# A change to a kernel

A Trainium2 kernel in raw Bass. Each change is traced through the code before it is run; then its result is given, and at the end why.

## The inputs

From the reference program:

~~~python
D_MODEL = 1024
BATCH = 1
SEQ = 512
DEPTH = 1
D_CONV = 1024
CONV_K = 31
D_RNN = 1280
LRU_HEADS = 16
LRU_BLOCK = D_RNN // LRU_HEADS
LRU_CONV_K = 4
LRU_C = 8.0
D_FF = ((int(math.ceil(8 * D_MODEL / 3)) + 255) // 256) * 256
IN_SPLITS = (2 * D_CONV, D_RNN, D_RNN, D_MODEL, D_MODEL)
D_IN = sum(IN_SPLITS)
EPS = 1e-6
D_FF_2 = 2816
N_MOD = 9
GLA_HEADS = 4
GLA_DK = D_MODEL // 2
GLA_DV = D_MODEL
GLA_HK = GLA_DK // GLA_HEADS
GLA_HV = GLA_DV // GLA_HEADS
GLA_RANK = 16
GLA_TAU = 16.0
GLA_CHUNK = 64
FOX_HEADS = 16
FOX_HD = D_MODEL // FOX_HEADS
FOX_W = FOX_HEADS * FOX_HD
Q_BLOCK = 128
SPLITS = (GLA_DK, GLA_DK, GLA_DV, GLA_RANK, GLA_DV, FOX_W, FOX_W, FOX_W, FOX_HEADS, D_MODEL, D_MODEL)
IN_COLS = 2 * GLA_DK + 2 * GLA_DV + GLA_RANK + 3 * FOX_W + FOX_HEADS + 2 * D_MODEL
_drawn_inputs = setup_inputs
def setup_inputs(seed=0):
    out = dict(first_inputs(seed))
    for name, value in second_inputs(seed + 1).items():
        if name != "x":
            out[name + "_2"] = value
    return out
def setup_inputs(seed=0):
    import zlib
    import numpy as np
    out = dict(_drawn_inputs(seed))
    spreads = {}
    factors = {'norm1_g': 4.742,
     'b_in': 2.683,
     'conv_dw_b': 10.443,
     'conv_ln_g': 28.54,
     'conv_ln_b': 29.64,
     'conv_b_out': 20.989,
     'lru_conv_b': 3.307,
     'lru_ba': 29.467,
     'lru_bx': 25.29,
     'norm2_g': 11.569,
     'norm_f_g': 2.668,
     'g_post_2': 3.064,
     'b_a_2': 4.912,
     'b_f_2': 52.408,
     'g_gla_2': 64.879,
     'w_pb_2': 4.3}
    for name, (base, spread) in spreads.items():
        noise = np.random.default_rng([zlib.crc32(name.encode()), seed]).standard_normal(out[name].shape)
        drawn = base * np.exp(spread * noise) if base else spread * noise
        out[name] = __import__('jax').numpy.asarray(drawn.astype(out[name].dtype))
    for name, factor in factors.items():
        out[name] = (out[name] * factor).astype(out[name].dtype)
    return out
~~~

## The kernel

This version passes the check below. Parts that the changes do not touch are left out, as marked.

~~~python
from contextlib import ExitStack
import concourse.bass as bass
from concourse import mybir
F32 = mybir.dt.float32
F32R = mybir.dt.float32r
I32 = mybir.dt.int32
U8 = mybir.dt.uint8
ACT = mybir.ActivationFunctionType
ALU = mybir.AluOpType
AX_X = mybir.AxisListType.X
ds = bass.ds
P = 128
T = 512
D = 1024
KD = D // P
# ... lines 16 to 20 left out
FA, FB = 12, 10
# ... lines 22 to 24 left out
FOX_HEADS, FOX_HD = 16, 64
TAU = 16.0
UNITS = 4 * FOX_HEADS
# ... lines 28 to 32 left out
def make_plan():
# ... lines 34 to 37 left out
    order += [("qka", 16, 8), ("low", 2, 0), ("va", 16, 8), ("rv", 64, 32), ("qkb", 32, 16),
              ("pa", 16, 8), ("pb", 16, 8), ("wout", 16, 8)] + ffn(3)
# ... lines 40 to 55 left out
COLS = {}
# ... lines 57 to 65 left out
FILL_B = {}
_b = 0
for _n, _c in [("xb", 10), ("yb", 10), ("mix", 8), ("ffn1a", FA), ("ffn1b", FB), ("ffn2a", FA), ("ffn2b", FB), ("oa", 8),
               ("merged", 8), ("ffn3a", FA), ("ffn3b", FB)]:
    FILL_B[_n] = _b
# ... lines 71 to 82 left out
def build(nc, stream, ada, xT, cols_d, consts_d, masks_d, wa2_d, out, spill_ga, spill_gb, spill_rv):
    ctx = ExitStack()
    with ctx:
        def sb(name, shape, dt=F32):
            return ctx.enter_context(nc.sbuf_tensor(name, shape, dt))
        def sem(name):
            return ctx.enter_context(nc.semaphore(name))
# ... lines 90 to 94 left out
        b_hi = sb("b_hi", [P, FA, T], F32R)
        b_lo = sb("b_lo", [P, FA, T], F32R)
# ... lines 97 to 108 left out
        small = sb("small", [P, 8, 16])
# ... lines 110 to 115 left out
        ident = consts[:, 0, :]
        tri = consts[:, 1, :]
        def col(name, k):
            at, n = COLS[name]
            return cols[:, at + k:at + k + 1] if isinstance(k, int) else cols[:, ds(k + at, 1)]
        def tiles(at, n):
            return G[:, at:at + n * T].rearrange("p (n t) -> p n t", t=T)
        X = tiles(X0, KD)
# ... lines 124 to 132 left out
        ADA_SUM = G[:, KD * T + 2 * D:KD * T + 3 * D]
        SIL = tiles(KD * T + 3 * D, 2)
        QK = tiles(0, 8)
        LA = tiles(8 * T, 4)
        VA = G[:, 12 * T:20 * T].rearrange("p (n t) -> p n t", t=D)
        B0 = X0 + KD * T
        BC, KC, EE, EB, KQ, AD = (G[:, B0 + i * T:B0 + (i + 1) * T] for i in range(6))
        QX = G[:, B0 + 6 * T:B0 + 6 * T + 6 * P]
        AO = G[:, B0 + 6 * T + 6 * P:B0 + 6 * T + 12 * P]
        ON = G[:, B0 + 9 * T:B0 + 11 * T].rearrange("p (n t) -> p n t", t=GLA_V)
        LT = tiles(B0, 5)
        wa2 = G[0:16, B0 + 5 * T:B0 + 6 * T]
        RESET, LOW = sq[:, 0, :], sq[:, 1, :]
        E2 = [KC, EE]
        ONH = G[:, 0:8 * T].rearrange("p (h t e) -> p h t e", h=GLA_HEADS, e=GLA_V)
        R2 = G[:, B0:B0 + 8 * T].rearrange("p (n t) -> p n t", t=D)
        VB = VA
# ... lines 150 to 156 stand in the diff
        def pa_out(m):
            return PA7[:, m, :] if m < 7 else sq[:, 0, :]
        assert B0 + 11 * T <= G_END and 20 * T <= X0
        SQ8, PAIRS, SQ_FIRST = tiles(8 * T, KD), tiles(16 * T, 4), tiles(S0, KD)
        SQ_ACC = tmp[:, 1, :]
        bank = [ctx.enter_context(nc.psum_tensor(f"bank{i}", [P, T], F32)) for i in range(6)]
        pair = ctx.enter_context(nc.psum_tensor("bank6", [P, 2 * T], F32))
        bank += [pair[:, 0:T], pair[:, T:2 * T]]
        ADA_ACC = pair[:, :]
        AUX, BCAST = bank[4], bank[5]
        A5 = [G[:, S0 + j * T:S0 + (j + 1) * T] for j in (6, 7, 8)] + [XR[:, KR, LPAD:X_ST], a5[:, :]]
        IG = [AUX[:, :], BCAST[:, :], G[:, S0 + 5 * T:S0 + 6 * T], sq[:, 0, :], sq[:, 1, :]]
        SQUARED, SCANNED = bank[6][:, :], bank[7][:, :]
        raw_landed = [sem(f"raw_landed{i}") for i in range(RING)]
        hi_done = sem("hi_done")
# ... lines 172 to 175 left out
        b_val, b_hi_w, opb = sem("b_val"), sem("b_hi_w"), sem("opb")
# ... lines 177 to 209 left out
        fox_nf, fox_s, fox_m, fox_p, fox_t, fox_pt, fox_o, fox_out = (
# ... lines 211 to 219 left out
        class Steps:
            def __init__(self, eng, s):
                self.eng, self.s, self.n, self.i, self.per = eng, s, 0, None, 0
            def next(self, ins):
                self.n += 1
                ins.then_inc(self.s, 1)
                self.eng.wait_ge(self.s, self.n if self.i is None else self.i * self.per + self.n)
# ... lines 227 to 232 left out
            def begin(self, i, per):
                self.i, self.per, self.at = i, per, self.n
            def end(self, turns):
                assert self.n - self.at == self.per, (self.n - self.at, self.per)
# ... lines 237 to 240 left out
        def wait_evac(eng, name, i, j):
            t = PLAN[name][1] + j
            eng.wait_ge(evac[t % 4], i * per_turn(name)[1] + (t // 4 + 2))
        def bank_of(name, j):
            return bank[(PLAN[name][1] + j) % 4]
# ... lines 246 to 249 left out
        def _(sp):
            def load(base, i, s, at=0):
                p = base + s
                sp.wait_ge(lo_done, i * 8 + (p + 1))
                src = stream[p + at] if isinstance(i, int) else stream[ds(i * 8 + (p + at), 1)].rearrange("a p c -> p (a c)")
                sp.dma_start(raw[:, p % RING, :], src).then_inc(raw_landed[p % RING], 16)
            def load_run(base, n, at=0):
                whole = n // 8 * 8 if n >= 16 else 0
                if whole:
                    with sp.Fori(0, whole // 8) as i:
                        for s in range(8):
                            load(base, i, s, at)
                for s in range(whole, n):
                    load(base + s, 0, 0, at)
# ... lines 264 to 288 left out
        def _(pool):
# ... lines 290 to 314 left out
            at = 0
            for norm, stage, K in (("n1", "win", 0), ("n2", "mix", KD), ("post1", "dn2b", FB), ("pre2", "qka", 0),
                                   ("post2", "wout", KD),
                                   ("pre3", "gu3a", 0), ("post3", "dn3b", FB)):
                if K:
                    for k in range(1, KD - 1):
                        to = min(PLAN[stage][0] + ((k + 1) * K - 1) // 4 + 1 + AHEAD, NPANELS)
                        low_run(at, to)
                        add_up(NORM[norm], k)
                        at = to
                else:
                    to = PLAN[stage][0] + (AHEAD if at else 0)
                    low_run(at, to)
                    if norm != "n1":
                        add_pairs(NORM[norm])
                    at = to
                if stage == "win":
                    for k, to in zip(range(1, KD - 1), (32, 42, 52, 62, PLAN["ga"][0] + 6, PLAN["gb"][0] - 5)):
                        low_run(at, to)
                        at = to
# ... lines 335 to 339 left out
            low_run(at, NPANELS)
        @block.scalar
        def _(act):
            own = Steps(act, achain)
            def split(name, i, s):
# ... lines 345 to 350 left out
                act.activation(whi[:, p % SRING, :], raw[:, p % RING, :], ACT.Copy).then_inc(hi_done, 1)
            def tick(name, i, s, n=2):
                for x in range(s, s + n):
                    split(name, i, x + AHEAD)
# ... lines 355 to 360 left out
            def round_a(fill, val, shift=None, name=None):
                for k in range(KD):
                    if k in (0, 5, 6, 7):
                        tick(name, 0, max(k - 4, 0), 1)
                    act.wait_ge(a_val, val + k + 1)
                    if shift is None:
                        act.activation(a_hi[:, k, :], tmp[:, k % 2, :], ACT.Copy).then_inc(a_hi_w, 1)
                    else:
                        act.activation(a_hi[:, k, :], tmp[:, k % 2, :], ACT.Identity, bias=shift(k)).then_inc(a_hi_w, 1)
            def packed_tick(name, m, K):
                lo, hi = -(-m * K // 4), -(-(m + 1) * K // 4)
                tick(name, 0, lo, hi - lo)
            def wide_tick(name, i, j, begun=0):
                tick(name, i, *((begun, 5 - begun) if j == 0 else (4 + j, 1)))
# ... lines 375 to 379 left out
            def gates_turn(name, i, begun=0):
                for pr in range(2):
# ... lines 382 to 388 left out
                    act.activation(b_hi[:, ds(i * 2 + pr, 1), :].rearrange("p a t -> p (a t)"), tmp[:, pr, :],
                                   ACT.Copy).then_inc(b_hi_w, 1)
            def ffn_down(name, K, norm, copy):
                for m in range(KD):
                    packed_tick(name, m, K)
                    if copy:
                        wait_used(act, name, 0, ((m + 1) * K - 1) // 4)
                        act.activation(Y[:, m, :], bank_of(name, m)[:, :], ACT.Copy).then_inc(evac_of(name, m), 1)
# ... lines 397 to 417 left out
            act.activation(small[:, 7, 0:8], cols[:, COLS["c_2"][0]:COLS["c_2"][0] + 8], ACT.Silu).then_inc(silc, 1)
# ... lines 419 to 421 left out
            def glu_turn(i, begun=0):
                for pr in range(2):
# ... lines 424 to 427 left out
                    act.activation(R5[:, pr, :], bank[2 * pr + 1][:, :], ACT.Sigmoid,
# ... lines 429 to 433 left out
            for t in range(16, 16 + 2 * KR):
# ... lines 435 to 437 left out
                act.activation(XR[:, m + 1, LPAD:X_ST] if t < 16 + KR else RG[:, m, :], bank[t % 4][:, :],
                               ACT.Identity if t < 16 + KR else ACT.Gelu_apprx_tanh, bias=col("b_in", t))\
                   .then_inc(evac[t % 4], 1)
            def lru_gates(half):
                name = f"gates{half}"
                for o in range(10):
                    m, w = o // 2, o % 2
                    n = 5 * half + m
                    tick(name, 0, o, 1)
# ... lines 447 to 453 left out
            def lru_decay(half, some):
                for m in some:
                    n = 5 * half + m
                    wait_evac(act, f"gates{half}", 0, 2 * m)
                    if half == 0 and m == 3:
                        act.wait_ge(opb, FILL_B["xb"] + KR)
# ... lines 460 to 488 left out
            tick("ga", 0, 0, 1)
            lru_decay(0, (2, 3))
            tick("ga", 0, 1, 1)
            lru_decay(0, (4,))
            tick("ga", 0, 2, 3)
            for j in range(4):
                first_gate(0, j)
                if j < 3:
                    tick("ga", 0, 5 + j, 1)
            tick("ga", 1, 0, 1)
            lru_root(0)
            tick("ga", 1, 1, 4)
            for j in range(4):
                first_gate(1, j)
                if j < 3:
                    tick("ga", 1, 5 + j, 1)
            lru_gates(1)
            lru_decay(1, (0, 1))
            tick("gb", 0, 0, 1)
            lru_decay(1, (2, 3))
            tick("gb", 0, 1, 1)
            lru_decay(1, (4,))
            tick("gb", 0, 2, 2)
            lru_root(1)
            tick("gb", 0, 4, 1)
            for j in range(4):
                second_gate(0, j)
                if j < 3:
                    tick("gb", 0, 5 + j, 1)
            tick("gb", 1, 0, 5)
            for j in range(4):
                second_gate(1, j)
                if j < 3:
                    tick("gb", 1, 5 + j, 1)
            for s in range(k_panels(KR, KD)):
                tick("lruo", 0, s, 1)
                if s == 1:
                    for j in range(2):
                        act.wait_ge(stage_out[j], 16 * KD // 2)
                    act.wait_ge(opb, FILL_B["yb"] + KR)
# ... lines 529 to 537 left out
            for m in range(KD + 1):
                if m < KD:
                    tick("convo", 0, 2 * m)
                if m:
                    act.wait_ge(b_val, m)
                    act.activation(b_hi[:, m - 1, :], tmp[:, (m - 1) % 2, :], ACT.Copy).then_inc(b_hi_w, 1)
            for m in range(KD):
                tick("mix", 0, 2 * m)
# ... lines 546 to 555 left out
            for t in range(8):
                wide_tick("qka", t // 4, t % 4, 4 if t == 0 else 0)
                wait_used(act, "qka", t // 4, 4 + t % 4)
                act.activation(QK[:, t % 4 * 2 + t // 4, :], bank_of("qka", t)[:, :], ACT.Copy,
                               scale=float(P) ** -0.5 if t < 4 else 1.0).then_inc(evac_of("qka", t), 1)
            act.dma_start(wa2, wa2_d).then_inc(ld_w2, 16)
            tick("low", 0, 0)
            wait_used(act, "low", 0, 1)
            act.activation(LOW[0:16, :], AUX[0:16, :], ACT.Copy).then_inc(low_out, 1)
            act.activation(LOW[32:48, :], AUX[32:48, :], ACT.Identity, bias=cols[32:48, COLS["b_f_2"][0]:NCOLS])\
               .then_inc(low_out, 1)
            def softplus_step(func, scale, bias):
                for h in range(5):
                    rows = slice(0, P) if h < 4 else slice(32, 48)
# ... lines 570 to 574 left out
            for i in range(2):
                for s in range(8):
                    tick("va", i, s, 1)
                    if i == 0 and s < GLA_HEADS:
                        act.wait_ge(la_psum, s + 1)
                        act.activation(LA[:, s, :], bank[4 + s][:, :], ACT.Identity, bias=col("b_a_2", s)).then_inc(la_z, 1)
# ... lines 581 to 589 left out
                for t in range(4):
                    act.activation(VA[:, t, i * SOME:(i + 1) * SOME], bank_of("va", t)[:, :], ACT.Copy)\
                       .then_inc(evac_of("va", t), 1)
            act.wait_ge(f_split, 1)
            act.dma_start(FHL[48:64, :].bitcast(F32), FLO.bitcast(F32)).then_inc(ld_f, 16)
            with act.Fori(0, GLA_HEADS) as i:
                def wait_in(what):
                    act.wait_ge(gla_in, i * len(GLA_IN) + (GLA_IN.index(what) + 2))
                def wait_mm(what):
                    act.wait_ge(gla_mm, i * len(GLA_MM) + (GLA_MM.index(what) + 2))
                def keep_rows(t):
                    wait_used(act, "rv", i, 7 if t < 4 else 2 * t + 1)
                    act.wait_ge(rows_out[t % 2], i * 64 + 16 * (t // 2 + 1))
                    act.activation(tmp[:, t % 2, :], bank_of("rv", t)[:, :], ACT.Copy).then_inc(evac_of("rv", t), 1)
# ... lines 604 to 607 left out
                for label in GLA_EXP:
# ... lines 609 to 612 left out
                    elif kind in ("ef", "es"):
                        wait_in(f"d{arg}")
                        m = P >> arg
                        half = slice(0, m) if kind == "ef" else slice(m, 2 * m)
                        v = E2[arg % 2].rearrange("p (n m) -> p n m", m=2 * m)[:, :, half]
                        ins = act.activation(v, v, ACT.Exp, scale=-1 / TAU if kind == "ef" else 1 / TAU)
                    elif kind == "eo":
# ... lines 620 to 622 left out
                    elif kind == "ao":
                        keep_rows(5)
                        keep_rows(6)
                        tick("rv", i, 14, 1)
                        keep_rows(7)
                        tick("rv", i, 15, 1)
                        wait_mm("o1")
                        ins = act.activation(AO[:, 3 * P:6 * P], bank[7][:, 0:3 * P], ACT.Copy)
                    else:
                        out_ps = bank[4 + arg // 2][:, arg % 2 * GLA_V:(arg % 2 + 1) * GLA_V]
                        if kind == "sq":
                            wait_mm(f"pv{arg // 2}")
                            ins = act.activation(ON[:, arg, :], out_ps, ACT.Square, accum_out=small[:, 5, arg:arg + 1])
                        else:
                            wait_in("y")
                            ins = act.activation(ONH[:, ds(i, 1), arg, :].rearrange("p a e -> p (a e)"), out_ps, ACT.Copy,
                                                 scale=small[:, 6, arg:arg + 1])
                    ins.then_inc(gla_exp, 1)
                    if kind == "es":
                        if arg in (5, 6):
                            keep_rows(2 * arg - 10)
                            keep_rows(2 * arg - 9)
                        tick("rv", i, 2 * arg - 2)
            for j in range(2):
                act.wait_ge(rows_out[j], 16 * (4 * GLA_HEADS + 1))
            for dst, at, landed in ((R2, 0, ld_r), (VB, 8, ld_v)):
                for g in range(2):
                    act.dma_start(dst[:, :, g * SOME:(g + 1) * SOME], spill_rv[:, at + 4 * g:at + 4 * g + 4, :])\
                       .then_inc(landed, 16)
            def keep_qk(j):
                wait_used(act, "qkb", 0, 2 * j + 1)
# ... lines 654 to 660 stand in the diff
                               bias=small[:, 6, u % 4:u % 4 + 1], accum_out=small[:, 5, u % 4:u % 4 + 1])\
                   .then_inc(fox_p, 1)
            for j in range(2):
                tick("qkb", 0, 2 * j)
                keep_qk(j)
            act.wait_ge(ld_r, 32)
            for t in range(4):
                act.activation(R2[:, t, :], R2[:, t, :], ACT.Silu).then_inc(r_silu, 1)
            tick("qkb", 0, 4, 1)
            act.wait_ge(r_prod, 2 * GLA_HEADS)
            fox_exp(0)
            fox_exp(1)
            for m in range(KD):
                act.wait_ge(b_val, KD + m + 1)
                act.activation(b_hi[:, m, :], tmp[:, m % 2, :], ACT.Copy).then_inc(b_hi_w, 1)
                if m % 2 and m < 7:
# ... lines 677 to 701 stand in the diff
            act.dma_start(tiles(B0, 4), spill_rv[:, 3 * KD + 4:4 * KD, :]).then_inc(ld_gb, 16)
            for m in range(KD):
                act.wait_ge(ob_t, m + 1)
                act.activation(a_hi[:, m, :], bank[6 + m % 2][:, :], ACT.Copy).then_inc(a_hi_w, 1)
                if m % 2:
                    tick("pa", 0, 12 + m // 2, 1)
            act.wait_ge(ld_ga, 32)
            act.wait_ge(ld_gb, 32)
            for m in range(KD + 1):
                if m < KD:
                    act.activation(GA2[:, m, :], GA2[:, m, :], ACT.Sigmoid).then_inc(gate2, 1)
                    act.activation(gb2(m), gb2(m), ACT.Sigmoid).then_inc(gate2, 1)
                    tick("pb", 0, 2 * m)
                if m:
                    act.wait_ge(b_val, 2 * KD + m)
                    act.activation(b_hi[:, m - 1, :], tmp[:, (m - 1) % 2, :], ACT.Copy).then_inc(b_hi_w, 1)
            for m in range(KD):
                tick("wout", 0, 2 * m)
                wait_used(act, "wout", 0, 2 * m + 1)
                act.activation(Y[:, m, :], bank_of("wout", m)[:, :], ACT.Copy).then_inc(evac_of("wout", m), 1)
# ... lines 722 to 729 left out
        def _(pe):
            def panel(name, i, s, ks, out_ps, ops, first, last, q0=0, done=True, ready=None):
# ... lines 732 to 734 left out
                for q, k in enumerate(ks):
                    if ready:
                        pe.wait_ge(ready[0], ready[1] + k + 1)
                    c = slice((q0 + q) * P, (q0 + q + 1) * P)
# ... lines 739 to 741 left out
                    mm = pe.matmul(out_ps, w_hi, lo[:, k, :], start=False, stop=last and q == len(ks) - 1)
                if done:
                    mm.then_inc(used, 1)
# ... lines 745 to 747 left out
            OPA, OPB = (a_hi, a_lo), (b_hi, b_lo)
# ... lines 749 to 758 left out
            def wide_turn(name, i, ops, ready, fill, halves=(0, 1), beside=None):
                for h in halves:
                    for j in range(4):
# ... lines 762 to 765 left out
                        if beside:
                            beside(4 * h + j)
            def first_turn(name, ops, ready, fill, beside=None):
# ... lines 769 to 794 left out
            def sum_tile(k, value, done):
                for tt in range(4):
                    mm = pe.matmul(AUX[:, tt:tt + 1], value[:, tt * P:(tt + 1) * P], ones[:, 0:1],
                                   start=(k == 0 and tt == 0), stop=(k == KD - 1 and tt == 3), skip_group_check=True)
                if done is not None:
                    mm.then_inc(done, 1)
# ... lines 801 to 807 left out
            def sum_pairs(n, norm):
                for j in range(4):
                    pe.wait_ge(pair_ready, 4 * n + j + 1)
                    for tt in range(4):
                        mm = pe.matmul(AUX[:, tt:tt + 1], (SQ_FIRST[:, 2 * j] if n == 0 else PAIRS[:, j])[:, tt * P:(tt + 1) * P], ones[:, 0:1],
                                       start=(j == 0 and tt == 0), stop=(j == 3 and tt == 3), skip_group_check=True)
                    mm.then_inc(sq_summed, 2)
            def sum_both(k):
                pe.wait_ge(sq_ready, 8 * NORM["nf"] + k + 1)
                for tt in range(4):
                    mm = pe.matmul(AUX[:, 2 * tt:2 * tt + 2], sq[:, k % 2, tt * P:(tt + 1) * P], one_g2[:, k, :],
                                   start=(k == 0 and tt == 0), stop=(k == KD - 1 and tt == 3), skip_group_check=True)
                mm.then_inc(sq_summed, 1)
            def keep_warm(n):
                for _ in range(n):
                    pe.matmul(bank[7][:, 0:P], ones[:, :], ones[:, :], start=True, stop=True)
            def broadcast(n, src=small[:, 1, 0:4], dst=BCAST, warm=0):
                keep_warm(warm)
                pe.wait_ge(st_ready, n)
                for j in range(4):
                    mm = pe.matmul(dst[:, j * P:(j + 1) * P], src[:, j:j + 1].to_broadcast([P, P]), ident,
                                   start=j == 0, stop=j == 3, skip_group_check=True)
                mm.then_inc(bc_ready, 1)
            def ffn(n, norm, ada_mods, fill):
                for half, K in (("a", FA), ("b", FB)):
# ... lines 833 to 835 left out
                    if with_ada:
                        m0 = 0 if half == "a" else 6
                        def ada_sum(turns_done):
                            pe.wait_ge(ada_used, turns_done * 8 + (8 * m0 + ADA_SLOTS))
                            for j in range(8):
                                mm = pe.matmul(AUX[:, 8 + j:9 + j], ADA_SUM[:, j * P:(j + 1) * P], ones[:, 0:1],
                                               start=(j == 0), stop=(j == 7), skip_group_check=True)
                            mm.then_inc(ada_psum, 1)
# ... lines 844 to 847 left out
                        with pe.Fori(1, with_ada) as i:
                            wide_turn(name, i, OPA, opa, fill, beside=lambda n: ada_sum(i) if n == 2 else None)
# ... lines 850 to 857 left out
                    for m in range(KD):
                        tile_packed(name, m, K, OPB, opb, FILL_B[f"ffn{n}{half}"])
# ... lines 860 to 871 left out
            def lru_gates(half):
                name = f"gates{half}"
                for o in range(10):
# ... lines 875 to 877 left out
                    pe.wait_ge(opb, FILL_B["xb"] + 5 * half + ks[-1] + 1)
# ... lines 879 to 886 left out
            for m in range(KD):
                tile_packed("lruo", m, KR, OPB, opb, FILL_B["yb"])
# ... lines 889 to 903 left out
            for m in range(KD):
                tile8("mix", 0, m, OPB, opb, FILL_B["mix"], m == 0)
# ... lines 906 to 909 left out
            broadcast(5, src=small[:, 5, 0:4], warm=18)
            broadcast(6, src=small[:, 4, 0:4], dst=bank[6])
# ... lines 912 to 918 left out
            def row_panel(name, i, k, ops):
# ... lines 920 to 922 left out
                for j in range(4):
                    if k == 0:
                        bank_free(name, i, j)
                    c = slice(j * P, (j + 1) * P)
# ... lines 927 to 930 left out
                    mm = pe.matmul(out_ps, lo[:, k, c], w_hi, start=False, stop=k == KD - 1)
                mm.then_inc(used, 1)
# ... lines 933 to 938 left out
            for h in range(GLA_HEADS):
                pe.matmul(bank[4 + h][:, :], wa2[:, h * P:(h + 1) * P], LOW[0:16, :], start=True, stop=True)\
# ... lines 941 to 945 left out
            with pe.Fori(0, GLA_HEADS) as i:
                def wait_in(what):
                    pe.wait_ge(gla_in, i * len(GLA_IN) + (GLA_IN.index(what) + 2))
                def beside(l):
# ... lines 950 to 954 left out
                def wait_cp(what):
                    pe.wait_ge(gla_cp, i * len(GLA_CP) + (GLA_CP.index(what) + 2))
                def wait_exp(what):
                    pe.wait_ge(gla_exp, i * len(GLA_EXP) + (GLA_EXP.index(what) + 2))
                q_h = QK[:, ds(i * 2, 1), :].rearrange("p a t -> p (a t)")
                beside(0)
                wait_in("kc")
                for c in range(4):
                    cc = slice(c * P, (c + 1) * P)
                    mm = pe.matmul(bank[6][:, cc], KC[:, cc], q_h[:, cc], start=True, stop=True)
                mm.then_inc(gla_mm, 1)
                for l in range(1, 8):
# ... lines 967 to 969 left out
                    for c in range(4):
                        cc = slice(c * P, (c + 1) * P)
                        mm = pe.matmul(bank[6 + l % 2][:, cc], KQ[:, cc], KQ[:, cc], start=True, stop=True)
                    mm.then_inc(gla_mm, 1)
                    beside(l)
                wait_cp("c6")
                wait_in("kd")
                pe.matmul(bank[6][:, 0:3 * P], KQ[:, 0:P], QX[:, 0:3 * P], start=True, stop=True).then_inc(gla_mm, 1)
                wait_cp("c7")
                pe.matmul(bank[7][:, 0:2 * P], KQ[:, P:2 * P], QX[:, 3 * P:5 * P], start=True, stop=True)
                pe.matmul(bank[7][:, 2 * P:3 * P], KQ[:, 2 * P:3 * P], QX[:, 5 * P:6 * P], start=True, stop=True)\
                  .then_inc(gla_mm, 1)
                wait_cp("ao")
                wait_exp("ao")
                place = {(0, 1): 0, (0, 2): 1, (0, 3): 2, (1, 2): 3, (1, 3): 4, (2, 3): 5}
                for t in range(4):
                    out_ps = bank[4 + t // 2][:, t % 2 * GLA_V:(t % 2 + 1) * GLA_V]
                    for j in range(t + 1):
                        a = AD[:, t * P:(t + 1) * P] if j == t else AO[:, place[j, t] * P:(place[j, t] + 1) * P]
# ... lines 989 to 1008 stand in the diff
                    bank_free("qkb", 0, j)
                panel("qkb", 0, q // 2, (k, k + 1), bank_of("qkb", j)[:, :], OPA, k == 0, k == 6, q0=k % 4,
                      done=q % 2 == 1)
            def pa_panel(p):
                if p % 2 == 0:
                    bank_free("pa", 0, p // 2)
                half = p % 2
                panel("pa", 0, p, range(4 * half, 4 * half + 4), bank_of("pa", p // 2)[:, :], OPB, half == 0, half == 1)
            for j in range(2):
# ... lines 1018 to 1024 stand in the diff
            for m in range(KD):
                if m >= 2:
                    pe.wait_ge(b_val, KD + m - 1)
                for t in range(4):
                    mm = pe.transpose(bank[4 + m % 2][:, t * P:(t + 1) * P],
                                      ONH[:, m // 2, t, m % 2 * P:(m % 2 + 1) * P], ident)
                mm.then_inc(oa_t, 1)
# ... lines 1032 to 1060 stand in the diff
                    pe.wait_ge(opa, FILL_A["ob"] + m - 1)
                for t in range(4):
                    mm = pe.transpose(bank[6 + m % 2][:, t * P:(t + 1) * P], OB[:, t, m * P:(m + 1) * P], ident)
                mm.then_inc(ob_t, 1)
                if m % 2:
                    pa_panel(12 + m // 2)
            stage8("pb", OPA, opa, FILL_A["ob"], 2)
            for m in range(KD):
                tile8("wout", 0, m, OPB, opb, FILL_B["merged"], m == 0)
            sum_up(NORM["post2"])
            broadcast(9, warm=8)
            keep_warm(26)
            sum_pairs(2, "pre3")
            broadcast(10, warm=8)
            keep_warm(10)
# ... lines 1076 to 1078 left out
        def _(dve):
# ... lines 1080 to 1082 left out
            def settle():
                for s, n in ((opa, filled["a"]), (opb, filled["b"])):
                    if n:
                        dve.wait_ge(s, n)
            def rsqrt(value, n, scale, out=None):
                v, y, a, b = (small[:, r, 0:n] for r in range(4))
# ... lines 1089 to 1125 left out
            def ada_block(i, mod0, s):
                slot = s % ADA_SLOTS
                dve.wait_ge(ada_landed[slot], i * (16 * 8 // ADA_SLOTS) + (16 * 8 // ADA_SLOTS * mod0 + 16 * (s // ADA_SLOTS + 1)))
                c = small[:, 7, s:s + 1]
# ... lines 1130 to 1136 left out
            def gate_pair(name, i, pr, at):
                wait_evac(dve, name, i, 2 * pr)
                wait_used(dve, name, i, 5 + 2 * pr)
                dve.wait_ge(opb, i * 2 + (at + pr - 1))
                dve.tensor_tensor(tmp[:, pr, :], SIL[:, pr, :], bank_of(name, 2 * pr + 1)[:, :], ALU.mult)\
                   .then_inc(evac_of(name, 2 * pr + 1), 1)
                dve.wait_ge(b_hi_w, i * 2 + (at + pr + 1))
                dve.tensor_tensor(b_lo[:, ds(i * 2 + pr, 1), :].rearrange("p a t -> p (a t)"), tmp[:, pr, :],
                                  b_hi[:, ds(i * 2 + pr, 1), :].rearrange("p a t -> p (a t)").bitcast(F32),
                                  ALU.subtract).then_inc(opb, 1)
# ... lines 1147 to 1156 left out
            def ffn(n, with_ada):
                for half, K in (("a", FA), ("b", FB)):
# ... lines 1159 to 1161 left out
                    at = FILL_B[f"ffn{n}{half}"]
                    mod0 = 0 if half == "a" else 6
                    if ada_turns:
# ... lines 1165 to 1168 left out
                        def ada_turn(i, first):
                            for s in range(6):
                                ada_block(i, mod0, s)
                            gate_pair(name, i, 0, at)
# ... lines 1173 to 1176 left out
                            gate_pair(name, i, 1, at)
# ... lines 1178 to 1183 left out
                    if turns > ada_turns:
                        with dve.Fori(ada_turns, turns) as i:
                            for pr in range(2):
                                gate_pair(name, i, pr, at)
                    filled["b"] = at + K
# ... lines 1189 to 1203 left out
            for s, n in ((lo_done, RING), (used, SRING), (ada_used, ADA_SLOTS)):
                dve.memset(small[:, 4, 0:1], 0.0).then_inc(s, n)
                dve.wait_ge(s, n)
            for s in evac:
                dve.memset(small[:, 4, 0:1], 0.0).then_inc(s, 1)
                dve.wait_ge(s, 1)
            dve.memset(small[:, 5, 0:1], 0.0).then_inc(const_ready, 1)
# ... lines 1211 to 1229 left out
            own.next(dve.reciprocal(acc, w2))
# ... lines 1231 to 1242 left out
            def conv_taps(m, lo, hi):
                dst = U[:, m, PAD:U_ST]
                even, odd = bank[6][:, :], bank[7][:, :]
                for k in range(lo, hi):
# ... lines 1247 to 1250 left out
                    elif k == 1:
# ... lines 1252 to 1264 left out
            for m in range(KD):
                i, j = m // 2, m % 2
                dve.wait_ge(evac[2 * j + 1], i + 2)
                dve.scalar_tensor_tensor(out=U[:, m + 1, PAD:U_ST], in0=bank[2 * j][:, :], scalar=col("b_in", 2 * m),
# ... lines 1269 to 1273 left out
            def lru_conv(m):
                wait_evac(dve, "win", 0, 16 + m)
                dst, acc = XR[:, m, LPAD:X_ST], bank[6 + m % 2][:, :]
# ... lines 1277 to 1285 left out
                dve.tensor_copy(b_hi[:, m, :], dst).then_inc(b_hi_w, 1)
                dve.wait_ge(b_hi_w, m + 1)
                dve.tensor_tensor(b_lo[:, m, :], dst, b_hi[:, m, :].bitcast(F32), ALU.subtract).then_inc(opb, 1)
# ... lines 1289 to 1302 left out
            def lru_scan(half):
                for m in range(5):
# ... lines 1305 to 1312 left out
                    dve.tensor_copy(b_hi[:, n, :], RG[:, n, :]).then_inc(b_hi_w, 1)
                    dve.wait_ge(b_hi_w, KR + n + 1)
                    dve.tensor_tensor(b_lo[:, n, :], RG[:, n, :], b_hi[:, n, :].bitcast(F32), ALU.subtract)\
                       .then_inc(opb, 1)
# ... lines 1317 to 1326 left out
            filled["b"] = FILL_B["yb"] + KR
# ... lines 1328 to 1335 left out
            dve.tensor_scalar(small[:, 1, 0:4], AUX[:, 0:4], 1.0 / D, None, ALU.mult).then_inc(st_ready, 1)
# ... lines 1337 to 1361 left out
            for m in range(KD + 1):
                if m < KD:
                    if m > 1:
                        dve.wait_ge(opb, FILL_B["mix"] + m - 1)
# ... lines 1366 to 1370 left out
                    dve.tensor_tensor(tmp[:, m % 2, :], tmp[:, m % 2, :], GB[:, m, :], ALU.add).then_inc(b_val, 1)
                if m:
                    dve.wait_ge(b_hi_w, FILL_B["mix"] + m)
                    dve.tensor_tensor(b_lo[:, m - 1, :], tmp[:, (m - 1) % 2, :], b_hi[:, m - 1, :].bitcast(F32),
                                      ALU.subtract).then_inc(opb, 1)
            filled["b"] = FILL_B["mix"] + KD
# ... lines 1377 to 1386 left out
            r1, sum2, r12 = (small[:, r, 0:4] for r in (4, 6, 5))
            rsqrt(sums[:, :, 0], 4, 1.0 / D)
            own.next(dve.tensor_copy(r1, small[:, 1, 0:4]))
# ... lines 1390 to 1392 left out
            dve.tensor_tensor(r12, r1, small[:, 1, 0:4], ALU.mult).then_inc(st_ready, 2)
# ... lines 1394 to 1397 left out
            for k in range(KD):
                dve.scalar_tensor_tensor(out=X[:, k, :], in0=X[:, k, :], scalar=col("norm_f_g", k), in1=bank[6][:, :],
# ... lines 1400 to 1424 left out
            for s, n in ((gla_in, 1), (gla_cp, 1), (fox_out, 2), (fox_t, 2), (fox_o, 2), (fox_pt, 2), (fox_p, 2)):
                dve.memset(small[:, 4, 0:1], 0.0).then_inc(s, n)
                dve.wait_ge(s, n)
            for s, n in ((gla_exp, 1), (gla_mm, 1), (rows_out[0], 16), (rows_out[1], 16)):
                dve.memset(small[:, 4, 0:1], 0.0).then_inc(s, n)
# ... lines 1430 to 1440 left out
            own.next(dve.tensor_copy(FHL[32:48, :], f_log))
            dve.tensor_tensor(FLO, f_log, FHL[32:48, :].bitcast(F32), ALU.subtract).then_inc(f_split, 1)
            own.next(dve.tensor_copy(ONES_R, ones[:, :]))
            own.next(dve.tensor_tensor(small[32:64, 7, :], ident[32:64, 32:48], ident[32:64, 48:64], ALU.add))
            with dve.Fori(0, GLA_HEADS) as i:
# ... lines 1446 to 1456 left out
                def wait_exp(what):
                    dve.wait_ge(gla_exp, i * len(GLA_EXP) + (GLA_EXP.index(what) + 2))
                def wait_mm(what):
                    dve.wait_ge(gla_mm, i * len(GLA_MM) + (GLA_MM.index(what) + 2))
# ... lines 1461 to 1469 left out
                def level(l):
                    wait_mm(f"m{l}")
                    dve.memset(small[:, 4, 1:2], 0.0)
                    copy(f"c{l}", dve.copy_predicated(
                        AD.rearrange("p (c t) -> p c t", t=P),
                        masks[:, l:l + 1, :].to_broadcast([P, 4, P]),
                        bank[6 + l % 2][:, :].rearrange("p (c t) -> p c t", t=P)))
# ... lines 1477 to 1483 left out
                for l in range(1, 8):
# ... lines 1485 to 1493 left out
                    elif l == 6:
# ... lines 1495 to 1497 left out
                    level(l)
                for n, (at, c) in enumerate(((0, 1), (3, 2), (5, 3))):
                    give(f"x{n}", dve.tensor_tensor(QX[:, at * P:(at + 1) * P], q_h[:, c * P:(c + 1) * P],
                                                    EB[:, c * P:(c + 1) * P], ALU.mult))
                for n, (at, src, c) in enumerate(((4, 5, 2), (1, 3, 1), (2, 4, 1))):
                    give(f"x{n + 3}", dve.tensor_scalar(QX[:, at * P:(at + 1) * P], QX[:, src * P:(src + 1) * P],
                                                        EB[:, (c + 1) * P - 1:(c + 1) * P], None, ALU.mult))
                wait_exp("eo")
                give("kd", dve.tensor_tensor(KQ[:, 0:3 * P], k_h[:, 0:3 * P], E2[0][:, 0:3 * P], ALU.mult))
                wait_mm("o0")
                copy("ao", dve.tensor_copy(AO[:, 0:3 * P], bank[6][:, 0:3 * P]))
                wait_exp("sq3")
                own.begin(i, RSQRT_STEPS)
                rsqrt(small[:, 5, 0:4], 4, 1.0 / GLA_V)
                own.end(GLA_HEADS)
# ... lines 1513 to 1534 stand in the diff
                for g in range(2):
                    v = ONH[:, 2 * g:2 * g + 2, t, :]
                    dve.tensor_tensor(v, v, R2[:, t, g * SOME:(g + 1) * SOME].rearrange("p (h e) -> p h e", h=2), ALU.mult)\
                       .then_inc(r_prod, 1)
            maximum(0)
            maximum(1)
            for j in range(2):
                dve.wait_ge(rows_out[j], 16 * (4 * GLA_HEADS + 1))
            for m in range(KD + 1):
                if m < KD:
                    dve.wait_ge(oa_t, m + 1)
                    if m >= 2:
                        dve.wait_ge(opb, FILL_B["oa"] + m - 1)
                    dve.tensor_scalar(tmp[:, m % 2, :], bank[4 + m % 2][:, :], col("g_gla_2", m), None, ALU.mult)\
                       .then_inc(b_val, 1)
                if m:
                    dve.wait_ge(b_hi_w, FILL_B["oa"] + m)
# ... lines 1552 to 1569 stand in the diff
                   .then_inc(opa, 1)
                if m == 4:
                    keep_pa(6)
            keep_pa(7)
            for m in range(KD + 1):
                if m < KD:
                    dve.wait_ge(gate2, 2 * m + 2)
                    wait_evac(dve, "pa", 0, m)
                    own.next(dve.tensor_tensor(GA2[:, m, :], pa_out(m), GA2[:, m, :], ALU.mult))
                    wait_used(dve, "pb", 0, 2 * m + 1)
                    dve.wait_ge(opb, FILL_B["merged"] + m - 1)
                    dve.tensor_tensor(tmp[:, m % 2, :], bank_of("pb", m)[:, :], gb2(m), ALU.mult)\
                       .then_inc(evac_of("pb", m), 1)
                    wait_evac(dve, "pb", 0, m)
                    dve.tensor_tensor(tmp[:, m % 2, :], tmp[:, m % 2, :], GA2[:, m, :], ALU.add).then_inc(b_val, 1)
                if m:
                    dve.wait_ge(b_hi_w, FILL_B["merged"] + m)
                    dve.tensor_tensor(b_lo[:, m - 1, :], tmp[:, (m - 1) % 2, :], b_hi[:, m - 1, :].bitcast(F32),
                                      ALU.subtract).then_inc(opb, 1)
            filled["a"], filled["b"] = FILL_A["ob"] + KD, FILL_B["merged"] + KD
# ... lines 1590 to 1630 left out
def kernel(**inputs):
# ... lines 1632 to 1648 left out
    at = np.cumsum([0, 512, 512, 1024, 16, 1024, 1024, 1024, 1024, 16, 1024, 1024])
    q_a, k_a, v_a, a_low, r_a, q_b, k_b, v_b, f_b, gate_a, gate_b = (w2[:, at[i]:at[i + 1]] for i in range(11))
# ... lines 1651 to 1695 left out
~~~

## The check

Each version is built for the chip and then run in the instruction-level simulator with its race detector on. The run must end, and the outputs must be finite and agree with the reference within bounds. A version can fail by a data race, a semaphore race, a deadlock, NaN or inf, wrong values, a read of memory that it has not written, or a refusal by the build. The simulator fills memory that was never written with NaN and refuses most reads of bytes that still belong to an earlier tile. The race detector takes semaphore waits and drains, with what follows from them, as order. Queue order serves between TensorE's matmuls and transposes, except in the row-tile case below; on another engine it does not order a compute instruction's write after an earlier compute instruction's read, whatever the distance. It also counts as data races, when nothing orders them, two engines on one PSUM bank and 32-partition quadrant, reads included; two matmuls from different row tiles of one tiling mode into one bank and quadrant; and two Pool instructions in which different Q7 cores both read or both write the same 16 partitions, the cores being counted from each operand's start partition. A wait on an engine's compute instruction covers its earlier compute instructions. Most reads of SBUF or PSUM bytes last written under another tensor's name are refused, padding included.

## Change 1, to the kernel above

~~~diff
--- before.py
+++ after.py
@@ -150,7 +150,9 @@
         OB = G[:, 0:8 * T].rearrange("p (n t) -> p n t", t=D)
         QF = tiles(8 * T, 4)
         PR, PT = tiles(B0, 2), tiles(B0 + 2 * T, 2)
-        FHL, FLO, NFH, ONES_R = b_lo[:, 9, :], b_lo[32:48, 10, :], b_hi[:, 8:10, :], b_lo[:, 8, 0:P]
+        FHL, FLO, NFH, ONES_R = b_lo[:, 9, :], b_lo[32:48, 10, :], b_hi[:, 8:12, :], b_lo[:, 8, 0:P]
+        def unit(u):
+            return u // 8 * 2 + u % 2, u % 8 // 2
         GA2, PA7 = tiles(12 * T, KD), tiles(B0 + 4 * T, 7)
         def gb2(m):
             return QF[:, m, :] if m < 4 else tiles(B0, 4)[:, m - 4, :]
@@ -654,7 +656,7 @@
                 act.activation(QF[:, j % 4, :], bank_of("qkb", j)[:, :], ACT.Copy,
                                scale=FOX_HD ** -0.5 if j % 2 == 0 else 1.0).then_inc(evac_of("qkb", j), 1)
             def fox_exp(u):
-                n = (u % 4 + 1) * P
+                n = (unit(u)[1] + 1) * P
                 act.wait_ge(fox_m, u + 1)
                 act.wait_ge(fox_t, u + 1)
                 act.activation(PR[:, u % 2, 0:n], bank[6 + u % 2][:, 0:n], ACT.Exp,
@@ -677,25 +679,25 @@
                     tick("qkb", 0, 5 + m // 2, 1)
                 if m == 5:
                     keep_qk(2)
-            for u in range(UNITS + 1):
-                if 2 <= u < UNITS:
-                    fox_exp(u)
-                if u:
-                    w = u - 1
-                    n = (w % 4 + 1) * P
-                    act.wait_ge(fox_t, w + 3)
-                    act.wait_ge(fox_o, w + 1)
-                    act.activation(PT[:, w % 2, 0:n], bank[4 + w % 2][:, 0:n], ACT.Copy).then_inc(fox_pt, 1)
-                if u == 1:
+            for w in range(UNITS // 2):
+                for u in (2 * w, 2 * w + 1):
+                    n = (unit(u)[1] + 1) * P
+                    act.wait_ge(fox_t, u + 3)
+                    act.wait_ge(fox_o, u + 1)
+                    act.activation(PT[:, u % 2, 0:n], bank[4 + u % 2][:, 0:n], ACT.Copy).then_inc(fox_pt, 1)
+                if w == 0:
                     keep_qk(3)
-                if u < UNITS - 16:
-                    if u % 2 == 0:
-                        tick("qkb", 0, 8 + u // 2, 1)
-                elif u < UNITS and u % 4 < 3:
+                if w < UNITS // 2 - 8:
+                    tick("qkb", 0, 8 + w, 1)
+                for u in (2 * w + 2, 2 * w + 3):
+                    if u < UNITS:
+                        fox_exp(u)
+                for u in (2 * w, 2 * w + 1):
                     v = u - (UNITS - 16)
-                    tick("pa", 0, 3 * (v // 4) + v % 4, 1)
-                if u > 8 and u % 8 in (1, 3) and u // 8 < 7:
-                    keep_qk(2 * (u // 8 + 1) + u % 8 // 2)
+                    if v >= 0 and v % 4 < 3:
+                        tick("pa", 0, 3 * (v // 4) + v % 4, 1)
+                if w >= 4 and w % 4 < 2 and w // 4 < 7:
+                    keep_qk(2 * (w // 4 + 1) + w % 4)
             act.wait_ge(fox_o, UNITS + 2)
             act.dma_start(GA2[:, :, :], spill_rv[:, 2 * KD:3 * KD, :]).then_inc(ld_ga, 16)
             act.dma_start(QF[:, :, :], spill_rv[:, 3 * KD:3 * KD + 4, :]).then_inc(ld_gb, 16)
@@ -989,20 +991,23 @@
                         mm = pe.matmul(out_ps, a, VA[:, j, ds(i * GLA_V, GLA_V)], start=j == 0, stop=j == t)
                     if t % 2:
                         mm.then_inc(gla_mm, 1)
-            def scores(u):
-                h, t = u // 4, u % 4
-                n = (t + 1) * P
-                r = slice(FOX_HD * (h % 2), FOX_HD * (h % 2 + 1))
-                at = h // 2 % 2 * 2
-                s_ps = bank[6 + u % 2][:, 0:n]
-                pe.wait_ge(fox_p, u + 1)
-                if t == 0:
-                    pe.wait_ge(fox_nf, h + 1)
-                    wait_evac(pe, "qkb", 0, h // 2 * 2)
-                    wait_evac(pe, "qkb", 0, h // 2 * 2 + 1)
-                pe.matmul(s_ps, QF[r, at, t * P:(t + 1) * P], QF[r, at + 1, 0:n], start=True, stop=False)
-                pe.matmul(s_ps, ONES_R[32:64, :], NFH[32:64, h % 2, 0:n], start=False, stop=True)\
-                  .then_inc(fox_s, 1)
+            def scores(w):
+                for u in (2 * w, 2 * w + 1):
+                    h, t = unit(u)
+                    n = (t + 1) * P
+                    r = slice(FOX_HD * (h % 2), FOX_HD * (h % 2 + 1))
+                    at = h // 2 % 2 * 2
+                    pe.wait_ge(fox_p, u + 1)
+                    if u % 8 == 0:
+                        pe.wait_ge(fox_nf, h + 2)
+                        wait_evac(pe, "qkb", 0, h // 2 * 2)
+                        wait_evac(pe, "qkb", 0, h // 2 * 2 + 1)
+                    pe.matmul(bank[6 + u % 2][:, 0:n], QF[r, at, t * P:(t + 1) * P], QF[r, at + 1, 0:n], start=True, stop=False)
+                for u in (2 * w, 2 * w + 1):
+                    h, t = unit(u)
+                    n = (t + 1) * P
+                    pe.matmul(bank[6 + u % 2][:, 0:n], ONES_R[32:64, :], NFH[32:64, h % 4, 0:n], start=False, stop=True)\
+                      .then_inc(fox_s, 1)
             def qk_half(q):
                 j, k = q // 4, 2 * (q % 4)
                 if k == 0:
@@ -1018,7 +1023,6 @@
                 tile8("qkb", 0, j, OPA, opa, fill, False)
             pe.wait_ge(gla_exp, GLA_HEADS * len(GLA_EXP) + 1)
             scores(0)
-            scores(1)
             qk_half(8)
             qk_half(9)
             pe.wait_ge(r_prod, 2 * GLA_HEADS)
@@ -1032,29 +1036,34 @@
                 if m < 6:
                     qk_half(10 + m)
             pe.wait_ge(ld_v, 32)
-            for u in range(UNITS):
-                h, t = u // 4, u % 4
-                pe.wait_ge(fox_p, u + 3)
-                if u < 2:
-                    pe.wait_ge(b_val, 2 * KD - 1 + u)
-                pe.wait_ge(fox_out, u + 1)
-                for j in range(t + 1):
-                    c = slice(j * P, (j + 1) * P)
-                    mm = pe.transpose(bank[4 + u % 2][:, c], PR[:, u % 2, c], ident)
-                mm.then_inc(fox_t, 1)
-                if u < UNITS - 2:
-                    scores(u + 2)
-                if u < UNITS - 16:
-                    qk_half(16 + u)
-                elif u % 4 < 3:
-                    if u == UNITS - 16:
-                        pe.wait_ge(opb, FILL_B["oa"] + KD)
-                    pa_panel(3 * ((u - (UNITS - 16)) // 4) + u % 4)
-                pe.wait_ge(fox_pt, u + 3)
-                for j in range(t + 1):
-                    mm = pe.matmul(bank[4 + u % 2][:, 0:FOX_HD], PT[:, u % 2, j * P:(j + 1) * P],
-                                   VB[:, j, h * FOX_HD:(h + 1) * FOX_HD], start=j == 0, stop=j == t)
-                mm.then_inc(fox_o, 1)
+            for w in range(UNITS // 2):
+                two = (2 * w, 2 * w + 1)
+                for u in two:
+                    h, t = unit(u)
+                    pe.wait_ge(fox_p, u + 3)
+                    if u < 2:
+                        pe.wait_ge(b_val, 2 * KD - 1 + u)
+                    pe.wait_ge(fox_out, u + 1)
+                    for j in range(t + 1):
+                        c = slice(j * P, (j + 1) * P)
+                        mm = pe.transpose(bank[4 + u % 2][:, c], PR[:, u % 2, c], ident)
+                    mm.then_inc(fox_t, 1)
+                if w < UNITS // 2 - 1:
+                    scores(w + 1)
+                for u in two:
+                    if u < UNITS - 16:
+                        qk_half(16 + u)
+                    elif u % 4 < 3:
+                        if u == UNITS - 16:
+                            pe.wait_ge(opb, FILL_B["oa"] + KD)
+                        pa_panel(3 * ((u - (UNITS - 16)) // 4) + u % 4)
+                for u in two:
+                    h, t = unit(u)
+                    pe.wait_ge(fox_pt, u + 3)
+                    for j in range(t + 1):
+                        mm = pe.matmul(bank[4 + u % 2][:, 0:FOX_HD], PT[:, u % 2, j * P:(j + 1) * P],
+                                       VB[:, j, h * FOX_HD:(h + 1) * FOX_HD], start=j == 0, stop=j == t)
+                    mm.then_inc(fox_o, 1)
             pe.wait_ge(fox_out, UNITS + 2)
             for m in range(KD):
                 if m >= 2:
@@ -1513,22 +1522,23 @@
                 give("y", dve.tensor_copy(small[:, 6, 0:4], small[:, 1, 0:4]))
                 assert made[0] == len(GLA_IN) and copied[0] == len(GLA_CP)
             def forget_sums(h):
-                if h >= 2:
-                    dve.wait_ge(fox_s, 4 * (h - 1))
-                dve.tensor_scalar(NFH[32:64, h % 2, :], FHL[32:64, :].bitcast(F32),
+                if h >= 4:
+                    dve.wait_ge(fox_s, 8 * (h // 2 - 1))
+                dve.tensor_scalar(NFH[32:64, h % 4, :], FHL[32:64, :].bitcast(F32),
                                   small[32:64, 7, h:h + 1], None, ALU.mult).then_inc(fox_nf, 1)
             def maximum(u):
-                t = u % 4
+                t = unit(u)[1]
                 s_ps = bank[6 + u % 2]
                 dve.wait_ge(fox_s, u + 1)
                 own.next(dve.tensor_tensor(s_ps[:, t * P:(t + 1) * P], s_ps[:, t * P:(t + 1) * P], tri, ALU.add))
-                dve.tensor_reduce(small[:, 6, t:t + 1], s_ps[:, 0:(t + 1) * P], AX_X, ALU.max, negate=True)\
+                dve.tensor_reduce(small[:, 6, u % 4:u % 4 + 1], s_ps[:, 0:(t + 1) * P], AX_X, ALU.max, negate=True)\
                    .then_inc(fox_m, 1)
             def keep_pa(m):
                 wait_used(dve, "pa", 0, 2 * m + 1)
                 dve.tensor_copy(pa_out(m), bank_of("pa", m)[:, :]).then_inc(evac_of("pa", m), 1)
             dve.wait_ge(ld_f, 16)
             forget_sums(0)
+            forget_sums(1)
             for t in range(4):
                 dve.wait_ge(r_silu, t + 1)
                 dve.wait_ge(gla_exp, GLA_HEADS * len(GLA_EXP) + 1)
@@ -1552,18 +1562,22 @@
                     dve.tensor_tensor(b_lo[:, m - 1, :], tmp[:, (m - 1) % 2, :], b_hi[:, m - 1, :].bitcast(F32),
                                       ALU.subtract).then_inc(opb, 1)
             beside = [UNITS - 16 + u for u in (1, 4, 6, 9, 12, 14)]
-            for u in range(UNITS):
-                h, t = u // 4, u % 4
-                if u < UNITS - 2:
-                    maximum(u + 2)
-                if t == 0 and h < FOX_HEADS - 1:
-                    forget_sums(h + 1)
-                dve.wait_ge(fox_o, u + 3)
-                own.next(dve.reciprocal(small[:, 1, u % 2:u % 2 + 1], small[:, 5, t:t + 1]))
-                dve.tensor_scalar(OB[:, t, h * FOX_HD:(h + 1) * FOX_HD], bank[4 + u % 2][:, 0:FOX_HD],
-                                  small[:, 1, u % 2:u % 2 + 1], None, ALU.mult).then_inc(fox_out, 1)
-                if u in beside:
-                    keep_pa(beside.index(u))
+            for w in range(UNITS // 2):
+                two = (2 * w, 2 * w + 1)
+                if w < UNITS // 2 - 1:
+                    for u in two:
+                        maximum(u + 2)
+                if w % 4 == 0 and w < UNITS // 2 - 4:
+                    for e in range(2):
+                        forget_sums(w // 2 + 2 + e)
+                for u in two:
+                    h, t = unit(u)
+                    dve.wait_ge(fox_o, u + 3)
+                    own.next(dve.reciprocal(small[:, 1, u % 2:u % 2 + 1], small[:, 5, u % 4:u % 4 + 1]))
+                    dve.tensor_scalar(OB[:, t, h * FOX_HD:(h + 1) * FOX_HD], bank[4 + u % 2][:, 0:FOX_HD],
+                                      small[:, 1, u % 2:u % 2 + 1], None, ALU.mult).then_inc(fox_out, 1)
+                    if u in beside:
+                        keep_pa(beside.index(u))
             for m in range(KD):
                 dve.wait_ge(a_hi_w, FILL_A["ob"] + m + 1)
                 dve.tensor_tensor(a_lo[:, m, :], bank[6 + m % 2][:, :], a_hi[:, m, :].bitcast(F32), ALU.subtract)\
~~~

### Trace

1. The hunks, in order.
- Names: NFH grows from `b_hi[:, 8:10, :]` to `b_hi[:, 8:12, :]`; `unit(u)` gives head `u // 8 * 2 + u % 2` and tile `u % 8 // 2`.
- ACT `fox_exp`: width from `unit(u)[1]`; PR, banks 6/7, `small[:, 5..6, u % 4]`.
- ACT loop: 32 trips of two units; PT copies, ticks, exps, `keep_qk`; fox_t, fox_o, fox_pt, fox_m.
- PE `scores(w)`: both 64-row matmuls, then both ONES_R/NFH matmuls; banks 6 and 7, fox_p, fox_nf, fox_s.
- PE prologue: one `scores(0)`.
- PE loop: pairs of transposes, scores, qk/pa panels, output matmuls; banks 4/5.
- DVE `forget_sums`, `maximum`: slot h % 4, a new fox_s wait, `small[:, 6, u % 4]`; an extra `forget_sums(1)`.
- DVE loop: pairs; reciprocal from `small[:, 5, u % 4]`, OB, keep_pa.

2. Enumeration. u=0..7 gives (h,t) = (0,0),(1,0),(0,1),(1,1),…,(1,3); u=8 gives (2,0); u=63 gives (15,3). All 64 pairs appear once. Even units use bank 6 and even heads, odd units bank 7 and odd heads. PE, ACT and DVE all take widths from `unit`, so n agrees.

3. Is NFH inside its tensor, and free? `b_hi` is `[P, FA, T]` with FA=12, so slots 8..11 fit. The oa fill writes b_hi 0..7, as does merged. Slots 10 and 11 last served the twelve-wide ffn2a, whose results all later work consumes. FLO is `b_lo[32:48, 10, :]`, another tensor. `forget_sums` writes rows 32:64, all 512 columns, under the same tensor name that PE reads. The DVE operand is legal in SBUF, with the same start quadrant as before.

4. Does the NFH rotation hold? Slot h%4 was last read by head h-4, in pair h//2-2, whose units end at 8(h//2-1)-1. The wait `dve.wait_ge(fox_s, 8 * (h // 2 - 1))` covers them: head 4 waits 8, head 14 waits 48. Calls: heads 0 and 1 in the prologue, then at w=0 heads 2,3; w=4 heads 4,5; w=24 heads 14,15; `w < 28` ends it. PE waits `fox_nf, h + 2` at u%8==0: 2, then 4 at u=8, then 6 at u=16, finally 16 at u=56. `scores(8)` is issued in PE trip 7, and its six increments are complete after DVE trip 4, which needs only fox_s 12 from `scores(5)`. No cycle there.

5. Row tiles: can concurrent 64-row matmuls collide? QF rows 0:64 go to bank 6 and rows 64:128 to bank 7. `pair` spans two banks, split at T fp32 = 2 KiB, so the banks differ. Both following ones-matmuls use rows 32:64, one per bank. In bank 7 a 64-row tile precedes a 32-row tile; these are different tiling modes, outside the stated row-tile collision clause. The dependency between those two matmuls still crosses rows 64:128 to 32:64. The earlier odd-head sequence was the identical pair into one bank, and the check accepted it, so the bank relation is unaltered. What changes is that another bank's matmul stands between them.

6. Does interleaving two open accumulation groups lose a partial sum? The Trainium skill's PSUM page limits a first-matmul clear to the bank of its output. The start on bank 7 leaves bank 6's bits set, so both ones-matmuls add.

7. Banks 6/7 reuse. fox_p starts at 2. `scores(w)` waits u+1, meaning exp(u-2) is complete. exp(u) waits fox_m u+1, so DVE's maximum precedes it. When fox_s reaches 2w+1 DVE enters bank 6 while PE may write only bank 7 for this group. The next write to bank 6 waits on the exp. No same-bank overlap.

8. Progress, first trip. Prologue: scores(0) raises fox_s to 2, maximum(0), (1) and exp(0), (1) raise fox_p to 4. PE trip 0 waits 3 and 4, transposes to banks 4/5 and brings fox_t to 4. scores(1) waits fox_p 3 and 4, met. ACT copies wait fox_t 3,4 and fox_o 1,2 (starts at 2), giving fox_pt 4. PE outputs follow; DVE maximum(2), (3) need scores(1) only. ACT exp(2), (3) then need fox_m 3,4 and fox_t 3,4, met.

9. Middle trip w=10: transposes 20,21 need fox_p 23,24 from ACT trip 9 and fox_out 21,22 from DVE trip 9. Copies need fox_o 21,22, the outputs of units through 19. Each dependency points to an earlier trip or to an earlier place in this one. Last trip w=31 skips scores, maximum and exp in all three loops; fox_o and fox_out end at 66 = UNITS+2.

10. Small statistics. maximum(u) overwrites `small[:, 6, u % 4]`, last read by exp(u-4); fox_s u+1 implies fox_p u+1 and hence exp(u-2). exp(u) overwrites `small[:, 5, u % 4]`, last read by reciprocal(u-4) in the previous DVE trip and completed by `own.next` before maximum(u). For u=2w+2, the old reader is 2w-2 in trip w-1; this closes. The reciprocal column u%2 was read by output u-2, and PE waits `fox_out, u + 1` before the transpose behind fox_o u+3, so the write follows that read.

11. PR and PT. exp(u) waits fox_t u+1, so transpose u-2 has left PR. The PT copy waits fox_o u+1, so output u-2 has left PT. Banks 4/5 go PE, ACT, PE, DVE, guarded by fox_t, fox_pt, fox_o and fox_out in turn.

12. QF rotation. `keep_qk` for j=4,5 falls at ACT w=4,5, after exp(10) and exp(11), hence after fox_s 11: pair 0's reads in units 0..7 are over. They are needed by scores(8) in PE trip 7. j=14,15 fall at w=24,25 and are needed by scores(28) in trip 27. j=3 falls at w=0, before scores(4).

13. Panel banks and ticks. qk halves 16+u make panel 8+w in PE trip w; j=6 begins at u=8 and needs evac j=2, done in the prologue; j=9 begins at u=20 and needs j=5 from ACT w=5. The tick of trip w follows copies 2w and 2w+1; PE can finish panel 8+w without any further exp, since scores(w+1) needs only exps through 2w+1. The sequence of panels, 8..31 then pa 0..11, is unaltered. AHEAD's and SRING's values are left out; splitting further ahead than the ring would already be needed for this to stick.

14. pa banks. pa 2 begins at v=5 (w=26) and needs qkb 14 from ACT w=24. pa 4 begins with panel 8 at u=58 (w=29) and needs keep_pa(0), which DVE issues at u=49 after panels 0,1 at u=48,49. keep_pa(4) at u=60 needs panel 9, issued at u=60 in PE trip 30 before its output matmuls. keep_pa(5) at u=62 needs panel 11 at u=62. All are reachable.

15. Weighing: the riskiest new access is DVE rewriting the four-slot NFH while PE runs paired heads; `dve.wait_ge(fox_s, 8 * (h // 2 - 1))` closes it. The bank-7 accumulate across tile shapes keeps its earlier order. No fault remains in the printed lines; the forecast is a pass.

Verdict before the run: it passes the check (chance of passing: 87 in 100).

### Result

The version passed the check. It also gave the right result on a Trainium2 chip.

## Why change 1 passed

A near version deadlocked:

~~~text
DeadlockException: Deadlock detected!
simulate(): machine quiescent with 18 timeline(s) still parked — deadlock:
  core 0 I-10597: parked on SemWait { wait: SyncWait { sync_type: semaphore, id: 111, ant_name: Some("evac0"), wait_mode: sem_ge_imm, wait_value: Some(69), wait_reg: None }, receive_overhead_ns: 12 }
  core 0 I-1433: parked on SemWait { wait: SyncWait { sync_type: semaphore, id: 108, ant_name: Some("hi_done"), wait_mode: sem_ge_reg, wait_value: None, wait_reg: Some("Pool_tmp_1430") }, receive_overhead_ns: 35 }
[cut]
~~~

From that version to this one:

~~~diff
--- before.py
+++ after.py
@@ -697,5 +697,5 @@
                     if v >= 0 and v % 4 < 3:
                         tick("pa", 0, 3 * (v // 4) + v % 4, 1)
-                if w > 4 and w % 4 < 2 and w // 4 < 7:
+                if w >= 4 and w % 4 < 2 and w // 4 < 7:
                     keep_qk(2 * (w // 4 + 1) + w % 4)
             act.wait_ge(fox_o, UNITS + 2)
~~~

The easiest place to break is the retiming of the `keep_qk` calls when the 64-unit loop becomes 32 pairs. Now `if w >= 4 and w % 4 < 2 and w // 4 < 7:` calls `keep_qk(2 * (w // 4 + 1) + w % 4)`, so w=4 gives j=4, w=5 gives j=5, w=8 gives j=6, and w=25 gives j=15. No evacuation is skipped.

PE needs j=4 in trip 7: `scores(8)` has u=16, head 4, and runs `wait_evac(pe, "qkb", 0, h // 2 * 2)`. ACT reaches `keep_qk(4)` in trip 4, after exp(10) and exp(11), whose maxima need fox_s 11 and 12. The reads of QF by units 0 to 7 are therefore over.

The near version had `w > 4`. Only w=4 is lost, so `keep_qk(4)` never runs and its evac increment never comes. The printed SemWait on evac0 for 69 is likely PE in `scores(8)`; the message names no engine there, and the plan offset behind 69 is left out. Pool's wait on hi_done, with its register value, then likely starves because ACT stops splitting panels. The rule comes from the code: an evacuation's increment must be made, and by work that does not itself depend on what comes after PE's wait for it.

The trace in hindsight. Step 12 decided the near version's question: it places j=4,5 at ACT w=4,5 and their need at `scores(8)` in PE trip 7. Step 15 instead called the NFH rewrite the riskiest access.

Step 4 is false in "which needs only fox_s 12": DVE trip 4 also waits `fox_o, u + 3`, that is 11 and 12 for units 8 and 9. Those increments come from PE trip 4, so the conclusion stands.

Step 13 leaves AHEAD and SRING unread and guesses that the tick order suffices; the passing run settles that for this version. It also settles, for the checker, step 5's doubt about the interleaved row tiles, and the right result on the chip agrees.

To carry over. When a loop is regrouped into pairs, recompute which trip makes each rarely issued evacuation call, first index included, and set it against the trip in which the consumer waits for it.
